# A change to a kernel

A Trainium2 kernel in Tile for eight cores. Each change is traced through the code before it is run; then its result is given, and at the end why.

## The inputs

From the reference program:

~~~python
D_MODEL = 1024
BATCH = 1
SEQ = 512
DEPTH = 2
CTX_LEN = 256
GRID_W = 64
EPS = 1e-6
F32 = jnp.float32
ATT_HEADS = 8
ATT_KV_HEADS = 2
ATT_GROUP = ATT_HEADS // ATT_KV_HEADS
HEAD_DIM = 64
WINDOW = 128
WBLK = 128
ROPE_BASE = 10000.0
ROPE_AXIS_DIM = HEAD_DIM // 2
ROPE_FREQS = ROPE_AXIS_DIM // 2
GLA_HEADS = 4
GLA_DK = 64
GLA_DV = 128
GLA_RANK = 16
GLA_TAU = 16.0
RET_HEADS = 4
RET_DK = 64
RET_DV = 128
CHUNK = 64
N_BRANCH = 3
BRANCH_W = ATT_HEADS * HEAD_DIM
D_FF = 2816
CONV_W = 3
IN_SIZES = (
    ATT_HEADS * HEAD_DIM, ATT_KV_HEADS * HEAD_DIM, ATT_KV_HEADS * HEAD_DIM,
    GLA_HEADS * GLA_DK, GLA_HEADS * GLA_DK, GLA_HEADS * GLA_DV, GLA_HEADS * GLA_DV,
    2 * GLA_RANK,
    RET_HEADS * RET_DK, RET_HEADS * RET_DK, RET_HEADS * RET_DV, RET_HEADS * RET_DV,
    N_BRANCH * D_MODEL,
)
D_IN = sum(IN_SIZES)
kernel_name = 'hybrid_parallel_mixer_dit'
_drawn_inputs = setup_float32
def setup_float32(seed: int = 0) -> dict:
    key = jax.random.key(0)
    ks = jax.random.split(key, 24)
    D = D_MODEL
    def nrm(k, shape, scale):
        return jax.random.normal(k, shape, F32) * scale
    ret_base = jnp.log(-jnp.log(1.0 - 2.0 ** (-5.0 - jnp.arange(RET_HEADS, dtype=F32))))
    return {
        'x': nrm(ks[0], (BATCH, SEQ, D), 1.0),
        'c': nrm(ks[1], (BATCH, D), 1.0),
        'ctx': nrm(ks[2], (BATCH, CTX_LEN, D), 1.0),
        'c_ctx': nrm(ks[3], (D,), 1.0),
        'ada_w': nrm(ks[4], (DEPTH, D, 6 * D), 0.5 * D ** -0.5),
        'ada_b': nrm(ks[5], (DEPTH, 6 * D), 0.02),
        'norm1_g': 1.0 + nrm(ks[6], (DEPTH, D), 0.05),
        'norm2_g': 1.0 + nrm(ks[7], (DEPTH, D), 0.05),
        'w_in': nrm(ks[8], (DEPTH, D, D_IN), D ** -0.5),
        'attn_q_norm_g': 1.0 + nrm(ks[9], (DEPTH, HEAD_DIM), 0.05),
        'attn_k_norm_g': 1.0 + nrm(ks[10], (DEPTH, HEAD_DIM), 0.05),
        'attn_sink': nrm(ks[11], (DEPTH, ATT_HEADS), 0.5),
        'gla_gate_w': nrm(ks[12], (DEPTH, 2, GLA_RANK, GLA_HEADS * GLA_DK), GLA_RANK ** -0.5),
        'gla_gate_b': nrm(ks[13], (DEPTH, 2, GLA_HEADS * GLA_DK), 0.1),
        'gla_out_norm_g': 1.0 + nrm(ks[14], (DEPTH, GLA_DV), 0.05),
        'ret_log_decay': ret_base[None, None, :] + nrm(ks[15], (DEPTH, 2, RET_HEADS), 0.1),
        'ret_out_norm_g': 1.0 + nrm(ks[16], (DEPTH, RET_DV), 0.05),
        'w_branch': nrm(ks[17], (DEPTH, N_BRANCH, BRANCH_W, D), BRANCH_W ** -0.5),
        'w_out': nrm(ks[18], (DEPTH, D, D), D ** -0.5),
        'ffn_up': nrm(ks[19], (DEPTH, D, 2 * D_FF), D ** -0.5),
        'ffn_conv_w': nrm(ks[20], (DEPTH, CONV_W, 2 * D_FF), CONV_W ** -0.5),
        'ffn_conv_b': nrm(ks[21], (DEPTH, 2 * D_FF), 0.02),
        'ffn_down': nrm(ks[22], (DEPTH, D_FF, D), D_FF ** -0.5),
    }
def setup_float32(seed=0):
    import zlib
    import numpy as np
    out = dict(_drawn_inputs(seed))
    spreads = {}
    factors = {'attn_q_norm_g': 8.0,
     'attn_k_norm_g': 8.0,
     'attn_sink': 8.0,
     'gla_gate_b': 7.836,
     'gla_out_norm_g': 7.313,
     'ret_out_norm_g': 7.05,
     'ffn_conv_b': 6.754,
     'norm2_g': 2.982}
    for name, (base, spread) in spreads.items():
        noise = np.random.default_rng([zlib.crc32(name.encode()), seed]).standard_normal(out[name].shape)
        drawn = base * np.exp(spread * noise) if base else spread * noise
        out[name] = jnp.asarray(drawn.astype(out[name].dtype))
    for name, factor in factors.items():
        out[name] = (out[name] * factor).astype(out[name].dtype)
    return out
def setup_inputs():
    return {k: jnp.asarray(v).astype(jnp.bfloat16) for k, v in setup_float32(0).items()}
~~~

## The kernel

This version passes the check below. Parts that the changes do not touch are left out, as marked.

~~~python
from contextlib import ExitStack
import numpy as np
import ml_dtypes
from concourse import mybir
import concourse.bass as bass
AF = mybir.ActivationFunctionType
ALU = mybir.AluOpType
BF = mybir.dt.bfloat16
F32 = mybir.dt.float32
FR = mybir.dt.float32r
G8 = [list(range(8))]
EPS = 1e-6
# ... lines 13 to 21 left out
def const_tables():
# ... lines 23 to 39 left out
    I = np.eye(64)
# ... lines 41 to 50 left out
    mats = np.stack([ident, ones, zeros, bones], 1)
# ... lines 52 to 68 left out
    return (tab.astype(np.float32), mats.astype(b), rmats.astype(b), np.concatenate([lm, am], 1).astype(b), sel.astype(np.float32))
class LT:
    def __init__(self, make, tag, bufs):
        self.make, self.tag, self.bufs, self.tile = make, tag, bufs, None
# ... lines 73 to 76 left out
class PsumPhase:
# ... lines 78 to 80 left out
    def next(self):
        self.close()
        self.n += 1
        self.cm = self.tc.psum_pool(name="pp%d" % self.n, bufs=1)
# ... lines 85 to 91 left out
class Sched:
# ... lines 93 to 98 left out
    def op(self, eng, dur, fn, r=(), w=(), at=0, pri=0):
        i = len(self.ops)
        deps = set()
        for kind, items in (("r", r), ("w", w)):
            for it in items:
                lt, key = it if isinstance(it, tuple) else (it, None)
                if isinstance(lt, LT) and id(lt) not in self.seen:
                    self.seen.add(id(lt))
                    hist = self.tags.setdefault(lt.tag, [])
                    if len(hist) >= lt.bufs:
                        deps.update(j for j, _, _ in self.acc.get(id(hist[-lt.bufs]), []))
                    hist.append(lt)
                for j, k2, kd in self.acc.get(id(lt), []):
                    if (key is None or k2 is None or key == k2) and (kind == "w" or kd == "w"):
                        deps.add(j)
        for kind, items in (("r", r), ("w", w)):
            for it in items:
                lt, key = it if isinstance(it, tuple) else (it, None)
                self.acc.setdefault(id(lt), []).append((i, key, kind))
        deps.discard(i)
        self.ops.append([eng, dur, fn, deps, at, pri])
    def lat(self, a, b):
        return self.LAT.get((a, b), 190 if a == "PE" else 120)
    def run(self):
# ... lines 123 to 127 left out
        pri = [0] * n
        for i in range(n - 1, -1, -1):
            o = self.ops[i]
            pri[i] = o[1] + max([self.lat(o[0], self.ops[j][0]) + pri[j] for j in succ[i]] or [0]) + o[5]
# ... lines 132 to 136 left out
        while avail:
            best = None
            for e in {self.ops[i][0] for i in avail}:
                c = [i for i in avail if self.ops[i][0] == e]
                t = max(free.get(e, 0), min(ready[i] for i in c))
                k = max((i for i in c if ready[i] <= t), key=lambda i: (pri[i], -i))
# ... lines 143 to 164 left out
def emit(tc, ins, outs):
    nc = tc.nc
    V, A, PO, PE = nc.vector, nc.scalar, nc.gpsimd, nc.tensor
# ... lines 168 to 177 left out
    with ExitStack() as es:
# ... lines 179 to 182 left out
        pp = PsumPhase(tc)
        es.callback(pp.close)
# ... lines 185 to 188 left out
        def mm2(tag):
            return T(pp, [128, 1024], F32, tag)
        adma = nc.scalar.dma_start
        crow = T(cp, [16, 128], BF, "crow")
        mats = T(cp, [128, 4, 128], BF, "mats")
# ... lines 194 to 196 left out
        adma(out=mats[:], in_=mat_d[:, :, :])
        IDN, ONE, ZER, BON = [mats[:, n, :] for n in range(4)]
# ... lines 199 to 208 left out
        def load_win(l):
# ... lines 210 to 217 left out
            d["t1"] = T(wp, [128, 8, 128], BF, "wt1")
            dma(out=d["t1"][:, :, 0:64], in_=win[:, :, bass.ds(pid * 64, 64)])
            dma(out=d["t1"][:, :, 64:128], in_=win[:, :, bass.ds(typ * 64 + 512, 64)])
# ... lines 221 to 296 left out
        V.tensor_scalar(out=ce[:], in0=ce[:], scalar1=1e19, scalar2=None, op0=ALU.min)
        A.activation(out=ce[:], in_=ce[:], func=AF.Ln, bias=1.0)
        A.activation(out=cs[:], in_=ce[:], func=AF.Exp, scale=-1.0)
        V.tensor_tensor(out=csil[:], in0=crow[:], in1=cs[:], op=ALU.mult)
        load_vec()
        cps = T(pp, [128, 2, 8], BF, "B0")
        PE.transpose(cps[:].rearrange("p a b -> p (a b)"), csil[:], IDN[0:16, 0:16])
        cT = T(cp, [128, 2, 8], BF, "cT")
        V.tensor_copy(out=cT[:], in_=cps[:])
        xT = T(cp, [128, 8, 96], F32, "xT")
        xps = T(pp, [128, 8, 96], BF, "B1b")
        for k in range(8):
            PE.transpose(xps[:, k, :], xtok[:, k * 128:(k + 1) * 128], IDN[0:96, 0:96])
        V.tensor_copy(out=xT[:], in_=xps[:])
        pv = T(cp, [128, 52], F32, "pv")
        def do_vec():
            vps = T(pp, [128, 52], BF, "B3")
# ... lines 314 to 330 left out
        def conv_params(l):
            cps2 = T(pp, [128, 3, 8], BF, ("B0", "B2")[l])
# ... lines 333 to 338 left out
        def mod_mm(l):
            w = ada[l]
            ps = T(pp, [128, 6, 2], F32, "B1" if l else "B1a")
# ... lines 342 to 348 left out
        def mod_ag(l, ms):
            mod = T(cp, [128, 48, 2], F32, "mod%d" % l)
            modv = mod[:].rearrange("p (r t) s -> p r (t s)", r=8)
            with tc.collective(replica_groups=G8, shared_outs=[mod[:]], sems=1) as cc:
                (recv,) = cc.sems
                inc = cc.remote_dma_broadcast_einops(modv, ms[:].rearrange("p t s -> p (t s)"), remote_sem=recv,
                                                     repeat="R p f -> S p R f")
# ... lines 356 to 364 left out
        def warm(n, tag="B3"):
            wps = mm2(tag)
            for i in range(n):
                PE.matmul(wps[:, 0:512], lhsT=ZER, rhs=mats[:].rearrange("p a b -> p (a b)"), start=True, stop=True)
# ... lines 369 to 376 left out
        def n_ssq(sq, n, tag="B1a"):
            ps = T(pp, [128, n], F32, tag)
            for k in range(8):
                PE.matmul(ps[:], lhsT=ONE, rhs=sq[:, k, 0:n], start=(k == 0), stop=(k == 7))
            l_ = T(tp, [128, 96], F32, "nl")
            r = T(tp, [128, 96], F32, "nr")
            A.activation(out=l_[:, 0:n], in_=ps[:], func=AF.Ln, scale=1.0 / 1024, bias=epsc[:])
            A.activation(out=r[:, 0:n], in_=l_[:, 0:n], func=AF.Exp, scale=-0.5)
            return r
        def n_xa(g, Am):
            s = 0 if g < 2 else 1
            xa = T(ap, [128, 8, 32], F32, ("f9", "f8", "f7")[g])
            V.tensor_tensor(out=xa[:], in0=xT[:, :, g * 32:g * 32 + 32], in1=bc(Am, s, 32), op=ALU.mult)
            return xa
        def n_h(g, xa, r_ap, Bm):
            s = 0 if g < 2 else 1
            hs = T(ap, [128, 8, 32], BF, "hs%d" % g)
            V.tensor_tensor(out=xa[:], in0=xa[:], in1=r_ap.unsqueeze(1).to_broadcast([128, 8, 32]), op=ALU.mult)
            V.tensor_tensor(out=hs[:], in0=xa[:], in1=bc(Bm, s, 32), op=ALU.add)
            return hs
        def gather(hs, groups):
            hg = [T(ap, [128, 8, 256], BF, "hg%d" % g) for g in groups]
            with tc.collective(replica_groups=G8, shared_outs=[h[:] for h in hg], sems=len(groups)) as cc:
                incs = [cc.remote_dma_broadcast_einops(hg[g][:].rearrange("p k (r f) -> p k r f", r=8), hs[g][:],
                                                       remote_sem=cc.sems[g], repeat="R p k f -> S p k R f") for g in groups]
                for g in groups:
                    cc.wait_inc(cc.sems[g], incs[g], acquire=[hg[g][:]])
            return hg
        gsc = T(cp, [1, 8], BF, "gsc")
        def dma_gate(hg):
            dma(out=gsc[:], in_=hg[0:1, 0, 0:8])
        def proj1(ps, hg, w, o, m, g, c0=None):
            c0 = g * 256 if c0 is None else c0
            for k in range(8):
                PE.matmul(ps[:m, c0:c0 + 256], lhsT=w[:, k, o:o + m], rhs=hg[g][:, k, :], start=(k == 0), stop=(k == 7))
        def halves(n):
            return [(0, 512), (512, 768)] if n == 768 else [(0, 512)]
        def L(pool, shape, dt, tag, bufs=1):
            return LT(lambda: T(pool, shape, dt, tag), tag, bufs)
        def P2(tag):
            return L(pp, [128, 1024], F32, tag)
        def vd(n):
# ... lines 419 to 424 stand in the diff
            S.op("A", da(n), lambda: A.activation(out=e[:m], in_=ps_ap(), func=AF.Exp, scale=-1.0), r=[ps], w=[e])
            S.op("V", 269, lambda: V.tensor_scalar(out=e[:m], in0=e[:m], scalar1=1e19, scalar2=None, op0=ALU.min), w=[e])
            S.op("A", da(n), lambda: A.activation(out=l_[:m], in_=e[:m], func=AF.Ln, bias=1.0), r=[e], w=[l_])
            S.op("A", da(n), lambda: A.activation(out=out_ap(), in_=l_[:m], func=AF.Exp, scale=-1.0), r=[l_], w=[out])
        def mixer(l, M, hg):
            w = W[l]
            last = l == 1
            GO = [0, 1] if last else [0, 1, 2]
            NO = 256 * len(GO)
            nch = NO // 128
            gp, snk, gw = gps_[l]
            qkg = pv[:, R_QK + l:R_QK + l + 1]
            S = Sched()
            op = S.op
            vt = L(ap, [128, 6, 224], BF, "vt")
            ps1 = P2("B0")
            ps2 = P2("B3")
            gaps = L(pp, [32, 6, 128], BF, "B2")
            def vproj(g, vps):
                for i in range(2):
                    for k in range(8):
                        PE.matmul(vps[:, i, 0:224], lhsT=hg[g][:, k, i * 128:(i + 1) * 128], rhs=w["v"][:, k, :],
                                  start=(k == 0), stop=(k == 7))
            for g in range(3):
# ... lines 449 to 455 stand in the diff
            op("A", 691, lambda: A.activation(out=sq1[:], in_=ps1[:, 0:768], func=AF.Square), r=[ps1], w=[sq1])
            def f_gaps():
                for t in range(6):
                    PE.transpose(gaps[:, t, :], vt[:, t, 192:224], IDN)
            op("PE", 330, f_gaps, r=[vt], w=[gaps])
            gaT = L(ap, [32, 768], BF, "h0")
            op("A", 691, lambda: A.copy(out=gaT[:], in_=gaps[:].rearrange("p a b -> p (a b)")), r=[gaps], w=[gaT])
            zc1 = L(ap, [128, 512], FR, "f1")
            zs1 = L(ap, [128, 512], FR, "f2")
            op("V", 602, lambda: V.tensor_tensor(out=zc1[:], in0=zg[:, 0:512], in1=tabA[:, 0, :], op=ALU.mult), r=[zg], w=[zc1])
            op("P", 1219, lambda: PO.tensor_tensor(out=zs1[:], in0=zg[:, 0:512], in1=tabA[:, 1, :], op=ALU.mult), r=[zg], w=[zs1])
            for g in range(3):
                op("PE", 1040, lambda g=g: proj1(ps2, hg, w["t2"], 0, 128, g), w=[ps2], at=g * 1460)
            bps = [L(pp, [128, 512], F32, "B1a"), L(pp, [128, 256], F32, "B1b")]
            rq = L(ap, [128, 768], F32, "f8")
            for n_, (a, b) in enumerate(halves(768)):
                op("PE", (b - a) // 2, lambda n_=n_, a=a, b=b: PE.matmul(bps[n_][:, 0:b - a], lhsT=BON, rhs=sq1[:, a:b], start=True, stop=True),
                   r=[sq1], w=[bps[n_]])
                op("A", da(b - a) + 90, lambda n_=n_, a=a, b=b: A.activation(out=rq[:, a:b], in_=bps[n_][:, 0:b - a], func=AF.Ln,
                                                                             scale=1.0 / 64, bias=epsc[:]), r=[bps[n_]], w=[(rq, a)])
            op("A", 733, lambda: A.activation(out=rq[:], in_=rq[:], func=AF.Exp, scale=-0.5), w=[rq])
            gl = P2("B0")
            def f_gl():
                for c in (0, 768):
                    PE.matmul(gl[:, c:c + 1], lhsT=ZER, rhs=IDN[:, 0:1], start=True, stop=True)
                for r0, sh in ((0, 0), (64, 1)):
                    for a, b in ((0, 512 - sh), (512 - sh, 768)):
                        PE.matmul(gl[r0:r0 + 64, a + sh:b + sh], lhsT=gw[:, r0:r0 + 64], rhs=gaT[:, a:b], start=True, stop=True)
            op("PE", 500, f_gl, r=[gaT], w=[gl])
            rps = P2("B2")
            def f_rps():
                PE.matmul(rps[:, 0:512], lhsT=RM[0], rhs=zc1[:], start=True, stop=False)
                PE.matmul(rps[:, 0:512], lhsT=RM[1], rhs=zs1[:], start=False, stop=True)
                PE.matmul(rps[:, 512:768], lhsT=RM[0], rhs=zg[:, 512:768], start=True, stop=True)
            op("PE", 640, f_rps, r=[zc1, zs1, zg], w=[rps])
            gab = L(ap, [128, 769], F32, "f3")
            op("A", 785, lambda: A.activation(out=gab[:], in_=gl[:, 0:769], func=AF.Abs, bias=gp[:, 0:1]), r=[gl], w=[gab])
            gmn = L(ap, [128, 769], F32, "f4")
            op("V", 926, lambda: V.tensor_scalar(out=gmn[:], in0=gl[:, 0:769], scalar1=gp[:, 0:1], scalar2=0.0, op0=ALU.add, op1=ALU.min),
               r=[gl], w=[gmn])
            op("A", 828, lambda: A.activation(out=gab[:], in_=gab[:], func=AF.Exp, scale=-1.0, bias=sel[:, 2:3]), w=[gab])
            op("A", 734, lambda: A.activation(out=gab[:], in_=gab[:], func=AF.Ln, bias=1.0), w=[gab])
            kT = L(ap, [64, 768], FR, "f2")
            op("V", 869, lambda: V.tensor_tensor(out=kT[:], in0=rps[64:128, 0:768], in1=rq[64:128, :], op=ALU.mult), r=[rps, rq], w=[kT])
            qT = L(ap, [64, 768], FR, "f1")
            op("V", vd(NO), lambda: V.tensor_tensor(out=qT[:, 0:NO], in0=rps[0:64, 0:NO], in1=rq[0:64, 0:NO], op=ALU.mult),
               r=[rps, rq], w=[qT])
            z2 = L(ap, [128, 768], FR, "f5")
            op("V", 865, lambda: V.tensor_copy(out=z2[:], in_=ps2[:, 0:768]), r=[ps2], w=[z2])
# ... lines 505 to 516 left out
            op("V", 869, lambda: V.tensor_tensor(out=D1[:], in0=Fc(), in1=Fc()[:, :, 63:64].to_broadcast([128, 6, 128]), op=ALU.subtract),
               r=[FF], w=[D1])
# ... lines 519 to 521 left out
               r=[D1], w=[eN])
            op("A", 827, lambda: A.activation(out=eP[:], in_=D1[:].rearrange("p c t -> p (c t)"), func=AF.Exp, scale=sel[:, 3:4]),
               r=[D1], w=[eP])
            sm = L(ap, [128, 3, 6], F32, "sm")
            def f_sm():
                F0 = FF[:, 0:768].rearrange("p (c t) -> p c t", t=128)[:, :, 0]
                F1 = Fc()[:, :, 0]
                FL = Fc()[:, :, 127]
                FN = FF[:, 2:770].rearrange("p (c t) -> p c t", t=128)[:, :, 127]
                FM = Fc()[:, :, 63]
                for rows, fin, fout in ((slice(0, 64), F0, FL), (slice(64, 128), FN, F1)):
                    V.tensor_tensor(out=sm[rows, 0, :], in0=FM[rows], in1=fin[rows], op=ALU.subtract)
                    V.tensor_tensor(out=sm[rows, 1, :], in0=fout[rows], in1=fin[rows], op=ALU.subtract)
                    V.tensor_tensor(out=sm[rows, 2, :], in0=fout[rows], in1=FM[rows], op=ALU.subtract)
            op("V", 450, f_sm, r=[FF], w=[sm])
            se = L(ap, [128, 3, 6], F32, "se")
            op("A", 202, lambda: A.activation(out=se[:], in_=sm[:], func=AF.Exp, scale=sel[:, 3:4]), r=[sm], w=[se])
            blocks = [(b, [x for x in (b - 1, b, b + 1) if 0 <= x < 4]) for b in range(4)]
            if not last:
                blocks += [(4, []), (5, [])]
            Ya = L(ap, [64, NO], BF, "Ya")
            def att(b, ks):
                nb = len(ks)
                sp = P2("B2")
                o0 = 512 - nb * 128
                wd = 769 - o0
                xs = list(ks) + [4, 5]
                nx = len(xs)
                mx = L(tp, [128, 1], F32, "mx", 2)
                P = L(tp, [128, 648], BF, "P", 2)
                den = L(tp, [128, 2], F32, "den", 2)
                dg = L(tp, [128, 128], BF, "dg", 2)
                tps = L(pp, [128, 8, 128], F32, "B3")
                PT = L(tp, [128, 5, 128], BF, "PT", 2)
                def f_s():
                    q = qT[:, b * 128:(b + 1) * 128]
                    if nb:
                        masked = [x for x in ks if x != b]
                        PE.matmul(sp[:, o0:512], lhsT=q, rhs=kT[:, ks[0] * 128:(ks[-1] + 1) * 128], start=True, stop=False)
                        for n, x in enumerate(masked):
                            i = o0 + ks.index(x) * 128
# ... lines 563 to 569 stand in the diff
                   r=[sp, mx], w=[P, den])
                def f_d():
                    V.reciprocal(out=den[:, 1:2], in_=den[:, 0:1])
                    V.tensor_scalar(out=dg[:], in0=IDN, scalar1=den[:, 1:2], scalar2=None, op0=ALU.mult)
                op("V", 360, f_d, r=[den], w=[dg])
                def f_t():
                    for i in range(nx):
                        PE.matmul(tps[:, i, :], lhsT=P[:, i * 128:(i + 1) * 128], rhs=dg[:], start=True, stop=True)
                op("PE", 66 * nx, f_t, r=[P, dg], w=[tps])
                op("A", da(128 * nx), lambda: A.copy(out=PT[:, 0:nx, :], in_=tps[:, 0:nx, :]), r=[tps], w=[PT])
                def f_v():
# ... lines 581 to 587 stand in the diff
            def fill(wt, o):
                out = []
                for a, b, gs in pieces:
                    ps = L(pp, [128, 512], F32, "B1%s" % "ab"[nbank[0] % 2])
                    nbank[0] += 1
                    for g in gs:
                        op("PE", 1040, lambda ps=ps, g=g, a=a: proj1(ps, hg, wt, o, 128, g, g * 256 - a), w=[ps])
                    out.append((ps, a, b))
                return out
            def sig(parts, out, out_ap):
                e = L(tp, [128, NO], BF, "sge", 2)
                l_ = L(tp, [128, NO], F32, "th", 2)
                for ps, a, b in parts:
                    op("A", da(b - a), lambda ps=ps, a=a, b=b: A.activation(out=e[:, a:b], in_=ps[:, 0:b - a], func=AF.Exp, scale=-1.0),
                       r=[ps], w=[(e, a)])
                op("V", vd(NO) // 3, lambda: V.tensor_scalar(out=e[:], in0=e[:], scalar1=1e19, scalar2=None, op0=ALU.min), w=[e])
                op("A", da(NO), lambda: A.activation(out=l_[:], in_=e[:], func=AF.Ln, bias=1.0), r=[e], w=[l_])
                op("A", da(NO), lambda: A.activation(out=out_ap(), in_=l_[:], func=AF.Exp, scale=-1.0), r=[l_], w=[out])
            def mgate(t):
                sig(fill(w["mg"], t * 128), (Gsend, t), lambda: Gsend[:, t, :])
            mgate(0)
            for b, ks in blocks:
                att(b, ks)
            psk = P2("B0")
            def f_rot(ps, i):
                PE.matmul(ps[:, 0:512], lhsT=RM[i], rhs=zc2[:], start=True, stop=False)
                PE.matmul(ps[:, 0:512], lhsT=RM[i + 1], rhs=zs2[:], start=False, stop=True)
                PE.matmul(ps[:, 512:768], lhsT=RM[i], rhs=z2[:, 512:768], start=True, stop=True)
            op("PE", 640, lambda: f_rot(psk, 4), r=[z2, zc2, zs2], w=[psk])
            kin = L(ap, [128, 768], BF, "h2")
            op("V", 869, lambda: V.tensor_tensor(out=kin[:], in0=psk[:, 0:768], in1=eN[:], op=ALU.mult), r=[psk, eN], w=[kin])
            ktp = L(pp, [128, 6, 128], BF, "B0")
            def f_ktp():
                for c in range(6):
                    PE.transpose(ktp[:, c, :], kin[:, c * 128:(c + 1) * 128], IDN)
            op("PE", 400, f_ktp, r=[kin], w=[ktp])
            ktok = L(ap, [128, 6, 128], BF, "h0")
            op("A", 691, lambda: A.copy(out=ktok[:], in_=ktp[:]), r=[ktp], w=[ktok])
            dsp = P2("B0")
            def f_dsp():
                for c in range(6):
# ... lines 629 to 631 left out
            op("V", 869, lambda: V.tensor_tensor(out=dsw[:], in0=dsp[:, 0:768].rearrange("p (c t) -> p c t", t=128),
                                                 in1=se[:, 2, :].unsqueeze(2).to_broadcast([128, 6, 128]), op=ALU.mult), r=[dsp, se], w=[dsw])
# ... lines 634 to 648 left out
            op("V", 869, lambda: V.tensor_tensor(out=Sb[:], in0=St[:], in1=se[:, 0, :].unsqueeze(2).to_broadcast([128, 6, 128]), op=ALU.mult),
               r=[St, se], w=[Sb])
            psq = P2("B0")
            op("PE", 640, lambda: f_rot(psq, 2), r=[z2, zc2, zs2], w=[psq])
            qin = L(ap, [128, 768], BF, "h3")
            op("V", 869, lambda: V.tensor_tensor(out=qin[:], in0=psq[:, 0:768], in1=eP[:], op=ALU.mult), r=[psq, eP], w=[qin])
            Aat = L(ap, [128, 2, 6, 128], BF, "Aat")
            def intra(c0, c1):
                ps = L(pp, [128, 2, 4, 128], F32, "B0")
                nn = c1 - c0
                def f():
                    for dr in range(2):
                        rw = slice(dr * 64, dr * 64 + 64)
                        zr = ZER[rw, 0:64]
# ... lines 663 to 668 left out
                            PE.matmul(ps[pf, dr, i, :], lhsT=kf, rhs=qin[rw, o:o + 128], start=True, stop=True)
                            PE.matmul(ps[pl, dr, i, pl], lhsT=kl, rhs=qin[rw, o + hi * 64:o + hi * 64 + 64], start=True, stop=True)
                            PE.matmul(ps[pl, dr, i, pf], lhsT=zr, rhs=zr, start=True, stop=True)
                op("PE", 220 * nn, f, r=[kin, qin], w=[ps])
                op("V", vd(256 * nn), lambda: V.tensor_tensor(out=Aat[:, :, c0:c1, :], in0=ps[:, :, 0:nn, :],
                                                             in1=lm.unsqueeze(2).to_broadcast([128, 2, nn, 128]), op=ALU.mult),
                   r=[ps], w=[(Aat, c0)])
            intra(0, 4)
            if not last:
                intra(4, 6)
            mgate(1)
            rparts = fill(w["r"], 0)
            sr = L(ap, [128, NO], BF, "Yl")
            r16 = L(ap, [128, NO], BF, "Ylr")
            for ps, a, b in rparts:
                op("A", da(b - a) + 90, lambda ps=ps, a=a, b=b: A.activation(out=r16[:, a:b], in_=ps[:, 0:b - a], func=AF.Copy, scale=gp[:, 4:5]),
                   r=[ps], w=[(r16, a)])
            sig(rparts, sr, lambda: sr[:])
            rg = L(ap, [128, NO], F32, "f4")
            op("V", vd(NO), lambda: V.tensor_tensor(out=rg[:], in0=r16[:], in1=sr[:], op=ALU.mult), r=[r16, sr], w=[rg])
            mgate(2)
            lo_ps = P2("B0")
            def f_lo():
                for c in range(nch):
                    o = slice(c * 128, c * 128 + 128)
                    PE.matmul(lo_ps[:, o], lhsT=vt[:, c, 64:192], rhs=Aat[:, 0, c, :], start=True, stop=False)
                    PE.matmul(lo_ps[:, o], lhsT=vt[:, c, 64:192], rhs=Aat[:, 1, c, :], start=False, stop=False)
                    PE.matmul(lo_ps[:, o], lhsT=Sb[:, c, :], rhs=qin[:, o], start=False, stop=True)
            op("PE", 190 * nch, f_lo, r=[vt, Aat, Sb, qin], w=[lo_ps])
            sqo = L(ap, [128, NO], BF, "h0")
            op("A", da(NO), lambda: A.activation(out=sqo[:], in_=lo_ps[:, 0:NO], func=AF.Square), r=[lo_ps], w=[sqo])
            y1 = L(ap, [128, NO], F32, "f3")
            op("V", vd(NO), lambda: V.tensor_tensor(out=y1[:], in0=lo_ps[:, 0:NO], in1=rg[:], op=ALU.mult), r=[lo_ps, rg], w=[y1])
            ro_ps = P2("B0")
            def f_ro():
                for a, b in halves(NO):
                    PE.matmul(ro_ps[:, a:b], lhsT=ONE, rhs=sqo[:, a:b], start=True, stop=True)
            op("PE", 330, f_ro, r=[sqo], w=[ro_ps])
            ro = L(ap, [128, NO], F32, "f0")
            op("A", da(NO), lambda: A.activation(out=ro[:], in_=ro_ps[:, 0:NO], func=AF.Ln, scale=1.0 / 128, bias=epsc[:]), r=[ro_ps], w=[ro])
# ... lines 709 to 716 stand in the diff
            Yar = T(ap, [64, 8, NT], BF, "Yar")
            Gr = T(ap, [128, 24, NT], BF, "Gr")
            with tc.collective(replica_groups=G8, shared_outs=[Ylr[:], Yar[:], Gr[:]], sems=3) as cc:
                incs = []
                for n, (dst, src) in enumerate(((Ylr, Yl), (Yar, Ya), (Gr, Gsend))):
                    if n == 2:
                        sv = src[:].rearrange("p z (g s f) -> p (z g) s f", s=8, f=32)
                        dv = dst[:].rearrange("p (r z) (g f) -> p r (z g) f", z=3, f=32)
                    else:
                        sv = src[:].rearrange("p (g s f) -> p g s f", s=8, f=32)
                        dv = dst[:].rearrange("p r (g f) -> p r g f", f=32)
                    incs.append(cc.remote_dma_broadcast_einops(dv, sv, remote_sem=cc.sems[n], rearrange="R p a S f -> S p R a f"))
                for n, d in enumerate((Ylr, Yar, Gr)):
                    cc.wait_inc(cc.sems[n], incs[n], acquire=[d[:]])
            return Ylr, Gr, Yar
        def merge(l, M, Ylr, Gr, Yar):
            w = W[l]
            last = l == 1
            ng = 2 if last else 3
            NT = ng * 32
            S = Sched()
            op = S.op
            us = [L(ap, [128, 4, NT], BF, ("h4", "h3")[hf]) for hf in range(2)]
            n = 0
            for hf in range(2):
                acc = L(ap, [128, 4, NT], F32, ("f5", "f6")[hf])
                for z in (1, 2, 0):
                    ps = L(pp, [128, 4, 128], F32, "B%d" % (n % 4))
                    n += 1
                    def f(hf=hf, z=z, ps=ps):
                        for i in range(4):
                            m = hf * 4 + i
                            o = ps[:, i, 0:NT]
                            if z == 0:
                                for R in range(8):
                                    PE.matmul(o, lhsT=w["ba"][:, R, m * 128:(m + 1) * 128], rhs=Yar[:, R, :], start=(R == 0), stop=(R == 7))
                            else:
                                for h in range(4):
                                    PE.matmul(o, lhsT=w["bl"][:, (z - 1) * 4 + h, m * 128:(m + 1) * 128],
                                              rhs=Ylr[:, (z - 1) * 4 + h, :], start=(h == 0), stop=(h == 3))
                    op("PE", 1280 if z == 0 else 640, f, w=[ps], at=500 if z == 0 else 0)
                    gz = Gr[:, z * 8 + hf * 4:z * 8 + hf * 4 + 4, :]
                    if z == 1:
                        op("V", 469, lambda acc=acc, ps=ps, gz=gz: V.tensor_tensor(out=acc[:], in0=ps[:, :, 0:NT], in1=gz, op=ALU.mult),
                           r=[ps], w=[acc], at=1500)
                        continue
                    tm = L(ap, [128, 4, NT], F32, ("f7", "f8")[n % 2])
                    op("V", 469, lambda tm=tm, ps=ps, gz=gz: V.tensor_tensor(out=tm[:], in0=ps[:, :, 0:NT], in1=gz, op=ALU.mult),
                       r=[ps], w=[tm], at=1500)
                    dst = acc if z == 2 else us[hf]
                    op("V", 469, lambda dst=dst, acc=acc, tm=tm: V.tensor_tensor(out=dst[:], in0=acc[:], in1=tm[:], op=ALU.add),
                       r=[acc, tm], w=[dst])
            sq = L(ap, [128, 8, 96], BF, "Ylr")
            for mp in range(4):
                ps = L(pp, [128, 2, 128], F32, "B%d" % ((n + mp) % 4))
# ... lines 772 to 788 left out
            S.run()
            r = n_ssq(sq, NT, "B0")
# ... lines 791 to 793 left out
        def ffn(l, M, hg, hook=None):
# ... lines 795 to 799 left out
            S = Sched()
            op = S.op
            gT = L(ap, [128, 3, 770], BF, "Gsend")
            Ps = [L(ap, [128, 8, 256], BF, ("Gr", "Aat", "vt")[g]) for g in G]
            def off(g):
                return g * 256 + (1 if g == 2 else 0)
            def up_tile(t, o, m):
                pss = [P2("B%d" % (t % 2 * 2)), P2("B%d" % (t % 2 * 2 + 1))]
                def zero(ps):
                    for c in ([512] if last else [512, 769]):
                        PE.matmul(ps[:m, c:c + 1], lhsT=ZER[:, 0:m], rhs=IDN[:, 0:1], start=True, stop=True)
                for s in range(2):
                    op("PE", 30, lambda s=s: zero(pss[s]), w=[pss[s]])
                for s, g in ([(s, g) for g in G for s in range(2)] if t == 0 else [(s, g) for s in range(2) for g in G]):
                    op("PE", 1040, lambda s=s, g=g: proj1(pss[s], hg, w["up"], s * 352 + o, m, g, off(g)), w=[pss[s]], at=g * 1460)
                segs = [(0, NW)] if t < 2 else ([(0, 256), (256, 512)] if last else [(0, 512), (513, 769)])
                ys = [L(ap, [128, 770], F32, "f%d" % s) for s in range(2)]
                ybs = [L(ap, [128, 770], BF, "h%d" % (s * 2 + t % 2)) for s in range(2)]
                sg = L(ap, [128, 770], BF, ("Yl", "Ya")[t % 2])
                ab = L(ap, [128, 770], BF, "h4")
                e = L(tp, [128, 770], BF, "sge", 2)
                l_ = L(tp, [128, 770], F32, "th", 2)
                gk = [t] if t < 2 else [20, 21]
                eng, E_, k_ = ("P", PO, 2.4) if t < 2 else ("V", V, 0.5)
                for n_, (a, b) in enumerate(segs):
                    n = b - a
                    for s in range(2):
                        ps, y, yb = pss[s], ys[s], ybs[s]
                        def f_y(s=s, ps=ps, y=y, a=a, b=b):
                            A.activation(out=y[:m, a:b], in_=ps[:m, a:b], func=AF.Identity,
                                         scale=cw[:m, t, s * 4 + 1:s * 4 + 2], bias=cw[:m, t, s * 4 + 3:s * 4 + 4])
                        def f_l(s=s, ps=ps, y=y, a=max(a, 1), b=b):
                            V.scalar_tensor_tensor(out=y[:m, a:b], in0=ps[:m, a - 1:b - 1], scalar=cw[:m, t, s * 4:s * 4 + 1],
                                                   in1=y[:m, a:b], op0=ALU.mult, op1=ALU.add)
                        def f_r(s=s, ps=ps, y=y, yb=yb, a=a, b=b):
                            V.scalar_tensor_tensor(out=yb[:m, a:b], in0=ps[:m, a + 1:b + 1], scalar=cw[:m, t, s * 4 + 2:s * 4 + 3],
                                                   in1=y[:m, a:b], op0=ALU.mult, op1=ALU.add)
                        op("A", da(n) + 150, f_y, r=[ps], w=[(y, n_)])
                        op("V", vd(n) + 60, f_l, r=[ps], w=[(y, n_)])
                        op("V", vd(n) + 60, f_r, r=[ps, (y, n_)], w=[(yb, n_)])
# ... lines 840 to 846 stand in the diff
                            op("A", da(n), lambda a=a, b=b: A.activation(out=sg[:m, a:b], in_=l_[:m, a:b], func=AF.Exp, scale=-1.0),
                               r=[(l_, n_)], w=[(sg, n_)])
                    op(eng, int(n * k_) + 60, lambda a=a, b=b: E_.tensor_tensor(out=ab[:m, a:b], in0=ybs[0][:m, a:b], in1=ybs[1][:m, a:b], op=ALU.mult),
                       r=[(ybs[0], n_), (ybs[1], n_)], w=[(ab, n_)])
                    op("V", int(n * 0.52) + 70, lambda a=a, b=b: V.tensor_tensor(out=gT[:m, t, a:b], in0=sg[:m, a:b], in1=ab[:m, a:b], op=ALU.mult),
                       r=[(sg, n_), (ab, n_)], w=[(gT, gk[n_])])
            for t, (o, m) in enumerate(FT):
                up_tile(t, o, m)
            def dn(ps, g, m0, ts, first=False):
                for i in range(4):
                    m = m0 + i
                    for t in ts:
                        kk = FT[t][1]
                        PE.matmul(ps[:, i, :], lhsT=w["dn"][:kk, t, m * 128:(m + 1) * 128], rhs=gT[:kk, t, off(g):off(g) + 256],
                                  start=(t == 0 and (len(ts) == 3 or i % 2 == 0)), stop=(t == 2 and (len(ts) == 3 or i % 2 == 1)))
            def drain(ps, g, m0):
                s = 0 if g < 2 else 1
                op("V", 600, lambda: V.tensor_tensor(out=Ps[g][:, m0:m0 + 2, :], in0=ps[:, 0:2, :],
                                                     in1=M["G2"][:, m0:m0 + 2, s:s + 1].to_broadcast([128, 2, 256]), op=ALU.mult),
                   r=[ps], w=[(Ps[g], m0)], pri=4000 - 2000 * g)
                def f():
                    for i in (2, 3):
                        A.activation(out=Ps[g][:, m0 + i, :], in_=ps[:, i, :], func=AF.Copy, scale=M["G2"][:, m0 + i, s:s + 1])
                op("A", 760, f, r=[ps], w=[(Ps[g], m0 + 1)], pri=4000 - 2000 * g)
            acc = {}
            for g in (0, 1):
                for m0 in (0, 4):
                    ps = L(pp, [128, 4, 256], F32, {(0, 0): "B2", (0, 4): "B3", (1, 0): "B0", (1, 4): "B1"}[g, m0])
                    acc[g, m0] = ps
                    for t in range(2):
                        op("PE", 524, lambda ps=ps, g=g, m0=m0, t=t: dn(ps, g, m0, (t,), t == 0), r=[(gT, t)], w=[ps], pri=9000)
            for g in (0, 1):
                for m0 in (0, 4):
                    ps = acc[g, m0]
                    op("PE", 524, lambda ps=ps, g=g, m0=m0: dn(ps, g, m0, (2,)), r=[(gT, 20), (gT, 21)] if last else [(gT, 20)], w=[ps], pri=9000 - 3000 * g)
                    drain(ps, g, m0)
            if not last:
                for m0 in (0, 4):
                    ps = L(pp, [128, 4, 256], F32, "B2" if m0 == 0 else "B3")
                    op("PE", 1570, lambda ps=ps, m0=m0: dn(ps, 2, m0, (0, 1, 2)), r=[(gT, 0), (gT, 1), (gT, 20), (gT, 21)], w=[ps])
                    drain(ps, 2, m0)
            S.run()
            print("ffn model", l, S.end)
            Pr = [T(ap, [128, 8, 8, 32], BF, ("f2", "f3", "f4")[g]) for g in G]
            with tc.collective(replica_groups=G8, shared_outs=[p[:] for p in Pr], sems=len(G)) as cc:
                incs = []
                for g in G:
                    incs.append(cc.remote_dma_broadcast_einops(
                        Pr[g][:], Ps[g][:].rearrange("p m (s f) -> p m s f", s=8),
                        remote_sem=cc.sems[g], rearrange="R p m S f -> S p R m f"))
# ... lines 897 to 899 left out
        def f_sum(g, Pr):
            ps = T(pp, [128, 8, 32], F32, ("B2", "B3")[g])
# ... lines 902 to 909 left out
        sq = n_sq(0, 96)
        ms0 = mod_mm(0)
        r = n_ssq(sq, 96, "B2")
        xrs = []
        for g in range(3):
            xr = T(ap, [128, 8, 32], F32, ("f9", "f8", "f7")[g])
            V.tensor_tensor(out=xr[:], in0=xT[:, :, g * 32:g * 32 + 32],
                            in1=r[:, g * 32:g * 32 + 32].unsqueeze(1).to_broadcast([128, 8, 32]), op=ALU.mult)
            xrs.append(xr)
        mod0 = mod_ag(0, ms0)
        warm(8)
        M0 = mod_fin(0, mod0)
        hs = []
        for g in range(3):
            s_ = 0 if g < 2 else 1
            V.tensor_tensor(out=xrs[g][:], in0=xrs[g][:], in1=bc(M0["A1"], s_, 32), op=ALU.mult)
            hs_ = T(ap, [128, 8, 32], BF, "hs%d" % g)
            V.tensor_tensor(out=hs_[:], in0=xrs[g][:], in1=bc(M0["B1"], s_, 32), op=ALU.add)
            hs.append(hs_)
        hg = gather(hs, range(3))
        small_params(0)
        small_params(1)
        rmf = T(cp, [128, 6, 128], FR, "rmf")
        RM = [rmf[:, n, :] for n in range(6)]
        dma_gate(hg[0])
        load_tabs()
        V.tensor_copy(out=rmf[:], in_=rmb[:])
        dma_gate(hg[2])
        load_merge(0, W[0])
        load_conv()
        load_ffn(0, W[0])
        ada[1] = load_ada(1)
        E2 = mixer(0, M0, hg)
        pp.next()
        conv_params(0)
        conv_params(1)
        hg = merge(0, M0, *E2)
        dma_gate(hg[2])
        W[1] = load_win(1)
        load_win2(1, W[1])
        ms1 = mod_mm(1)
# ... lines 951 to 956 stand in the diff
        def entry(g):
            c0, s_, at = g * 32, (0 if g < 2 else 1), g * 1460
            ps0 = P2("B%d" % g)
            sq = L(tp, [128, 8, 32], BF, "sq", 2)
            xa = L(ap, [128, 8, 32], F32, ("f9", "f8", "f7")[g])
            nl = L(tp, [128, 32], F32, "nl", 2)
            nr = L(tp, [128, 32], F32, "nr", 2)
            h = L(ap, [128, 8, 32], BF, "hs%d" % g)
            hs[g] = h
            xv = xT[:, :, c0:c0 + 32]
            def f_sum():
                for R in range(8):
                    PE.matmul(ps0[:, 0:256], lhsT=IDN, rhs=Pr[g][:, R, :, :].rearrange("p a b -> p (a b)"),
                              start=(R == 0), stop=(R == 7))
            def f_ssq():
                for k in range(8):
                    PE.matmul(ps0[:, 512:544], lhsT=ONE, rhs=sq[:, k, :], start=(k == 0), stop=(k == 7))
            bp = 6000 - 2000 * g
            S.op("PE", 860, f_sum, w=[(ps0, 0)], at=at)
            S.op("V", 335, lambda: V.tensor_tensor(out=xv, in0=xv, in1=ps0[:, 0:256].rearrange("p (a b) -> p a b", b=32), op=ALU.add), r=[(ps0, 0)], w=[(xT, g)], at=at, pri=bp)
            S.op("A", 300, lambda: A.activation(out=sq[:], in_=xv, func=AF.Square), r=[(xT, g)], w=[sq], pri=bp)
            S.op("V", 335, lambda: V.tensor_tensor(out=xa[:], in0=xv, in1=bc(M1["A1"], s_, 32), op=ALU.mult), r=[(xT, g)], w=[xa], pri=bp)
            S.op("PE", 220, f_ssq, r=[sq], w=[(ps0, 1)], pri=bp)
            S.op("A", 170, lambda: A.activation(out=nl[:], in_=ps0[:, 512:544], func=AF.Ln, scale=1.0 / 1024, bias=epsc[:]), r=[(ps0, 1)], w=[nl], pri=bp)
            S.op("A", 120, lambda: A.activation(out=nr[:], in_=nl[:], func=AF.Exp, scale=-0.5), r=[nl], w=[nr], pri=bp)
            S.op("V", 335, lambda: V.tensor_tensor(out=xa[:], in0=xa[:], in1=nr[:].unsqueeze(1).to_broadcast([128, 8, 32]), op=ALU.mult),
                 r=[nr], w=[xa], pri=bp)
# ... lines 984 to 989 stand in the diff
        dma_gate(hg[2])
        load_merge(1, W[1])
        load_ffn(1, W[1])
        E2 = mixer(1, M1, hg)
        pp.next()
        hg = merge(1, M1, *E2)
        warm(8)
        Pr = ffn(1, M1, hg)
        osb, oall = {}, {}
        for g in range(2):
            ps = f_sum(g, Pr)
            xb = T(ap, [128, 8, 32], BF, "hs%d" % g)
            V.tensor_tensor(out=xb[:], in0=xT[:, :, g * 32:(g + 1) * 32], in1=ps[:], op=ALU.add)
            osb[g] = T(ap, [32, 1024], BF, ("f8", "f9")[g])
            for q in range(2):
                ops = T(pp, [32, 4, 128], BF, "B%d" % q)
                for m in range(4):
                    PE.transpose(ops[:, m, :], xb[:, q * 4 + m, :], IDN)
                (A.copy if q else V.tensor_copy)(out=osb[g][:, q * 512:(q + 1) * 512], in_=ops[:].rearrange("p a b -> p (a b)"))
            oall[g] = T(wp, [32, 8, 1024], BF, ("wba", "wbl")[g])
        with tc.collective(replica_groups=G8, shared_outs=[oall[0][:], oall[1][:]], sems=2) as cc:
            incs = [cc.remote_dma_broadcast_einops(oall[g][:], osb[g][:], remote_sem=cc.sems[g], repeat="R p f -> S p R f")
                    for g in range(2)]
            for g in range(2):
                cc.wait_inc(cc.sems[g], incs[g], acquire=[oall[g][:]])
        ov = outs[0][0].rearrange("(g r f) d -> g f r d", g=2, r=8)
        for g in range(2):
            dma(out=ov[g], in_=oall[g][:])
~~~

## The check

Each version is built for the chip and then run in the instruction-level simulator with its race detector on. The run must end, and the outputs must be finite and agree with the reference within bounds. A version can fail by a data race, a semaphore race, a deadlock, NaN or inf, wrong values, a read of memory that it has not written, or a refusal by the build. The simulator fills memory that was never written with NaN and refuses most reads of bytes that still belong to an earlier tile. Tile gives a tile its slot at its first write; tiles of one tag take their slots in the order in which the code first writes them, while other ready work may be reordered; a deadlock over slots is found when the kernel is built.

## Change 1, to the kernel above

~~~diff
--- before.py
+++ after.py
@@ -419,6 +419,11 @@
             return int(n * 1.042) + 70
         def da(n):
             return int(n * 0.833) + 90
+        def keep_warm(S, tag, n):
+            f = L(pp, [128, 512], F32, tag)
+            for i in range(n):
+                S.op("PE", 110, lambda: PE.matmul(f[:, 0:256], lhsT=ZER, rhs=mats[:, 0:2, :].rearrange("p a b -> p (a b)"), start=True, stop=True),
+                     w=[f], pri=-100000)
         def sigm(S, ps, ps_ap, out, out_ap, n, m=128):
             e = L(tp, [128, n], BF, "sge", 2)
             l_ = L(tp, [128, n], F32, "th", 2)
@@ -449,7 +454,7 @@
                 vps = L(pp, [128, 2, 256], F32, ("B1a", "B2", "B1b")[g])
                 op("PE", 1650, lambda g=g, vps=vps: vproj(g, vps), w=[vps], at=g * 1460)
                 op("V", 531, lambda g=g, vps=vps: V.tensor_copy(out=vt[:, 2 * g:2 * g + 2, :], in_=vps[:, :, 0:224]), r=[vps], w=[(vt, g)])
-                op("PE", 1040, lambda g=g: proj1(ps1, hg, w["t1"], 0, 128, g), w=[ps1], at=g * 1460, pri=4000)
+                op("PE", 1040, lambda g=g: proj1(ps1, hg, w["t1"], 0, 128, g), w=[ps1], at=g * 1460)
             zg = L(ap, [128, 768], FR, "f0")
             op("A", 784, lambda: A.activation(out=zg[:], in_=ps1[:, 0:768], func=AF.Copy, scale=qkg), r=[ps1], w=[zg])
             sq1 = L(ap, [128, 768], BF, "h1")
@@ -563,7 +568,7 @@
                             PE.matmul(sp[:, i:i + 128], lhsT=IDN, rhs=am[:, 0 if x < b else 1, :], start=False, stop=(n == len(masked) - 1))
                     PE.matmul(sp[:, 512:768], lhsT=q, rhs=kT[:, 512:768], start=True, stop=True)
                     PE.matmul(sp[:, 768:769], lhsT=IDN, rhs=snk[:], start=True, stop=True)
-                op("PE", 330 + nb * 190, f_s, r=[qT, kT], w=[sp])
+                op("PE", 330 + nb * 190, f_s, r=[qT, kT], w=[sp], pri=6000 if b == 0 else 0)
                 op("V", vd(wd), lambda: V.tensor_reduce(out=mx[:], in_=sp[:, o0:769], axis=mybir.AxisListType.X, op=ALU.max, negate=True),
                    r=[sp], w=[mx])
                 op("A", da(wd) + 150, lambda: A.activation(out=P[:, 0:wd], in_=sp[:, o0:769], func=AF.Exp, bias=mx[:], accum_out=den[:, 0:1]),
@@ -581,7 +586,7 @@
                     for i, x in enumerate(xs):
                         PE.matmul(tps[0:64, 6, :], lhsT=vt[:, x, 0:64], rhs=PT[:, i, :], start=(i == 0), stop=(i == nx - 1))
                 op("PE", 66 * nx, f_v, r=[PT, vt], w=[tps])
-                op("V", 198, lambda: V.tensor_copy(out=Ya[:, b * 128:(b + 1) * 128], in_=tps[0:64, 6, :]), r=[tps], w=[(Ya, b)])
+                op("V", 198, lambda: V.tensor_copy(out=Ya[:, b * 128:(b + 1) * 128], in_=tps[0:64, 6, :]), r=[tps], w=[(Ya, b)], pri=3000 if b == blocks[-1][0] else 0)
             Gsend = L(ap, [128, 3, NO], BF, "Gsend")
             pieces = [(0, 512, [0, 1])] + ([] if last else [(512, 768, [2])])
             nbank = [0]
@@ -709,8 +714,10 @@
             op("A", da(NO), lambda: A.activation(out=ro[:], in_=ro[:], func=AF.Exp, scale=-0.5), w=[ro])
             Yl = L(ap, [128, NO], BF, "h1")
             op("V", vd(NO), lambda: V.tensor_tensor(out=Yl[:], in0=y1[:], in1=ro[:], op=ALU.mult), r=[y1, ro], w=[Yl])
+            keep_warm(S, "B1a", 20)
             S.run()
             print("mixer model", l, S.end)
+            warm(8, "B0")
             ng = len(GO)
             NT = ng * 32
             Ylr = T(ap, [128, 8, NT], BF, "Ylr")
@@ -840,7 +847,7 @@
                         if s == 0:
                             op("A", da(n), lambda a=a, b=b, yb=yb: A.activation(out=e[:m, a:b], in_=yb[:m, a:b], func=AF.Exp, scale=-1.0),
                                r=[(yb, n_)], w=[(e, n_)])
-                            op(eng, int(n * k_ * 0.5) + 60, lambda a=a, b=b: E_.tensor_scalar(out=e[:m, a:b], in0=e[:m, a:b], scalar1=1e19, scalar2=None,
+                            op("V", n // 3 + 70, lambda a=a, b=b: V.tensor_scalar(out=e[:m, a:b], in0=e[:m, a:b], scalar1=1e19, scalar2=None,
                                                                                               op0=ALU.min), w=[(e, n_)])
                             op("A", da(n), lambda a=a, b=b: A.activation(out=l_[:m, a:b], in_=e[:m, a:b], func=AF.Ln, bias=1.0),
                                r=[(e, n_)], w=[(l_, n_)])
@@ -951,6 +958,7 @@
         mod1 = mod_ag(1, ms1)
         warm(8)
         Pr = ffn(0, M0, hg)
+        warm(8, "B0")
         M1 = mod_fin(1, mod1)
         S = Sched()
         hs = {}
@@ -984,6 +992,7 @@
             S.op("V", 335, lambda: V.tensor_tensor(out=h[:], in0=xa[:], in1=bc(M1["B1"], s_, 32), op=ALU.add), r=[xa], w=[h], pri=bp)
         for g in range(3):
             entry(g)
+        keep_warm(S, "B3", 30)
         S.run()
         hg = gather([hs[g] for g in range(3)], range(3))
         pp.next()
~~~

### Trace

1. The hunks in order.
 - Hunk 1: new `keep_warm(S, tag, n)`, one PSUM tile [128,512] F32 and n scheduled PE matmuls into columns 0:256, `pri=-100000`.
 - Hunk 2: `pri=4000` leaves the `proj1` op into `ps1` (B0).
 - Hunk 3: `f_s` of block 0 (tile `sp`, B2) gets pri 6000.
 - Hunk 4: the last block's copy into `Ya` gets pri 3000.
 - Hunk 5: `keep_warm(S, "B1a", 20)` before the mixer's `S.run()`, then `warm(8, "B0")`.
 - Hunk 6: the min on `e` in `ffn` always goes to the Vector engine.
 - Hunk 7: `warm(8, "B0")` after `ffn(0, ...)`.
 - Hunk 8: `keep_warm(S, "B3", 30)` in the entry schedule.

2. Operands of `keep_warm`. `mats[:, 0:2, :]` is 2 x 128 = 256 bf16 columns over 128 partitions; `ZER` is [128,128]; `f[:, 0:256]` is 1 KiB per partition inside one 2 KiB bank. The dtypes match the existing `warm`. `ZER` and `mats` are loaded by `adma(out=mats[:], ...)` and hold finite constants. The lambda captures only `f`, local to each call, so late binding does no harm. Nothing reads `f`, so the zeros reach no output.

3. PSUM space. In the mixer's phase B0, B2 and B3 hold two banks each (P2 is 4 KiB) and B1a and B1b one each: 8 banks. `f` under B1a is 2 KiB, exactly its bank. After `pp.next()` the tags B0 to B3 hold two banks each, again 8; `f` under B3 is smaller than that slot. `warm("B0")` is [128,1024] F32, two banks, the size B0 already has in both phases. No tag is new and none grows.

4. Does the B1a filler overwrite a gate tile still being read? `keep_warm` is recorded last. On first sight of `f`, `deps.update(j for j, _, _ in self.acc.get(id(hist[-lt.bufs]), []))` takes every access of the previous B1a tile. In layer 0 each `fill` makes two tiles, so the last B1a tile is `mgate(2)` columns 0:512, with its Exp reader. In layer 1 one tile is made per fill: mgate0 B1a, mgate1 B1b, r B1a, mgate2 B1b. The last B1a tile is r's, read by the Copy into `r16` and the Exp in `sig`. All of these are recorded earlier, so the first filler comes after them, and Tile's release orders the chip's accesses.

5. Do the negative priorities distort the rest? Each filler writes unkeyed `f`, so the 20 form a chain; the first has about -2,000,000. `max([...])` over successors takes the largest, and the Exp and Copy readers have `e` and `r16` consumers, so those keep their values. A filler goes only when no better PE op is ready at time t; it may delay one by 110 ns. That is time, not a value.

6. Hunk 2. `proj1` for g=0 writes `ps1` columns 0:256, g=1 256:512 (same bank), g=2 512:768. Each closure issues all eight k before another op, so no two accumulation groups are open together in the bank; the Trainium skill's PSUM page says a second group's opening matmul would clear the first's bits, which only hurts an open group. The unkeyed `w=[ps1]` keeps g order. The `vps` tiles use B1a, B2 and B1b, not B0. Moving the priority changes order between independent ops only.

7. Hunks 3 and 4: can blocks overtake each other on a slot? Each `sp` is B2 with one buffer: f_s of block b depends on every access of block b-1's `sp`, and the first on `rps` accesses. So f_s runs 0,1,2,... in both layers. `tps` under B3 is chained likewise: f_t(b) waits for the `Ya` copy of b-1. `P`, `den`, `mx`, `dg` and `PT` have two buffers. Suppose f_d(5) is emitted before f_d(4): dg(5) depends on dg(3)'s accesses, so f_t(3) is out, and by the B3 chain f_t(2) also. Both slots then get free without needing block 4. No cycle there. `Ya` columns are written by distinct `(Ya, b)` and sent only after `S.run()`.

8. A narrower suspicion: `sig` writes `e` in keyed parts, `(e, 0)` and `(e, 512)`. Only the first sighting takes the tag dependency on the tile two back. Could layer 0's second part of mgate2's `e` be emitted before mgate1's Ln, leaving ScalarE blocked ahead of the op that frees the slot? That second part needs B1b after r's Exp and Copy, and r's B1b fill needed mgate1's second Exp. So at least two 1040 ns fills plus ScalarE work lie between, while mgate1 needs only its min and Ln. A continuously busy VectorE or ScalarE would be required for the inversion. The exact modelled times rest on unprinted lines, so this is possible but not shown; layer 1 has a single part and is immune.

9. Hunk 6. The op stays in-place on bf16 SBUF `e`, one tensor input and an immediate: legal on VectorE. `w=[(e, n_)]` keeps it after the Exp and before the Ln, `r=[(e, n_)]`. The engine string "V" agrees with `V.tensor_scalar`. The `ab` product remains on GpSimd for t<2, so `E_` is still used. min with 1e19 gives the same value on either engine.

10. The two `warm(8, "B0")`. In the mixer the last B0 tile is `ro_ps`, read by Ln in an already emitted schedule; the warm tile follows it and the pool closes later. After `ffn(0)` the last B0 tile is acc (1,0), drained by VectorE and ScalarE; `entry(0)` takes `ps0` from B0 next, after PE-only writes. No cycle forms, because none of those readers waits on the warm matmuls.

11. Hunk 8. `entry` uses B0 to B2; B3's last tile is `ffn`'s (2,4), with its drains emitted earlier. The 30 fillers touch that bank pair alone, apart from `ps0` columns 0:256 and 512:544 of other tags. `hg` follows in program order and `pp.next()` comes afterwards.

12. Weighing. No data value changes, every new PSUM tile fits an existing tag, and each has its waits. The riskiest new access is the B1a filler, closed by the `hist[-lt.bufs]` dependency in `op`. The residual risk is the reordering of step 8, a deadlock found at build, not supported by the printed timings. The forecast is a pass.

Verdict before the run: it passes the check (chance of passing: 84 in 100).

### Result

The version passed the check.

## Why change 1 passed

A near version deadlocked:

~~~text
concourse.bass_interp.DeadlockException: Deadlock detected!
Tile B1a_355_2165 (needed by I-2166, InstMatmult from kernel.py::425) is waiting for a slot of tag 'B1a' of pool 'pp3' (bufs=1); all of that tag's slots are held by B1a_328_2055.
If the tiles on a line above must be live at the same time, raise bufs= for their tag or give some of them another tag.
Core 0, ins I-2167, InstMatmult from kernel.py::425 deadlocked waiting for instruction I-2166, InstMatmult from kernel.py::425 to start in instruction I-2167
Core 0, ins I-2168, InstMatmult from kernel.py::425 deadlocked waiting for instruction I-2167, InstMatmult from kernel.py::425 to start in instruction I-2168
[cut]
~~~

From that version to this one:

~~~diff
--- before.py
+++ after.py
@@ -424,5 +424,5 @@
             for i in range(n):
                 S.op("PE", 110, lambda: PE.matmul(f[:, 0:256], lhsT=ZER, rhs=mats[:, 0:2, :].rearrange("p a b -> p (a b)"), start=True, stop=True),
-                     w=[(f, i)], pri=-100000)
+                     w=[f], pri=-100000)
         def sigm(S, ps, ps_ap, out, out_ap, n, m=128):
             e = L(tp, [128, n], BF, "sge", 2)
~~~

The riskiest place is the 20 fillers that share tag B1a with tiles still in use. In `op`, the wait on the older tile (`deps.update(... self.acc.get(id(hist[-lt.bufs]), []))`) is added only on the first sight of `f`, so only to filler 0. The other 19 get it through filler 0, because `w=[f]` has key None and `key is None or k2 is None or key == k2` makes every filler depend on the earlier ones.

The near version wrote `w=[(f, i)]`. The keys differ, so fillers 1 to 19 have no dependency at all and are ready from the start. `pri=-100000` does not hold them back: `run` picks among ops with `ready[i] <= t`, so an idle PE takes a filler however low its priority. A filler then becomes the first write of `f` while an older B1a tile is live.

That fits the message: B1a_355_2165, needed by a matmul in `keep_warm`, waits for the slot held by B1a_328_2055, and the following filler matmuls wait behind it. Likely, work that would release B1a_328 sits behind the stuck matmul on the PE. The slot rule comes from the message and Tile's first-write rule; the missing edges come from the code.

On a chip. No chip run of this version is shown, and a pass in the simulator leaves that open.

The trace in hindsight. The forecast was right. Steps 4 and 5 together decided it: the first filler waits for all accesses of the previous B1a tile, and unkeyed `f` makes the 20 a chain. Step 5 used the chain only for priorities, and step 12 credits `hist[-lt.bufs]` alone, which covers just one of the 20 fillers. One figure in step 5 is false: unkeyed `f` makes every earlier filler a dependency of each later one, and `max` over successors takes the last filler's value (about -100,000), so the first filler has about -200,000, not -2,000,000. The order of the work does not turn on it. Step 8 found the same first-sight gap in `sig`, with keys `(e, 0)` and `(e, 512)`; the passing version still has that form, and the result settles that no deadlock arises from it here. Steps 8 and 10 leaned on left-out lines: the unprinted timing and `mod_fin`.

To carry over. When ops are added to this scheduler on a shared one-buffer tag, check that every op on the new tile, not only the first one seen, inherits the wait for the older tile; distinct keys drop it, and a low priority does not replace it.
